# A change to a kernel

A Trainium2 kernel in raw Bass for eight cores. Each change is traced through the code before it is run; then its result is given, and at the end why.

## The inputs

From the reference program:

~~~python
D_MODEL = 2048
BATCH = 4
SEQ = 2048
DEPTH = 1
DEC_BATCH = 128
DEC_SEQ = 4
D_A = D_MODEL // 2
D_B = D_MODEL - D_A
DK = 128
H_A = D_A // DK
DV = D_A // H_A
CONV_W = 3
N_META = 16
CHUNK = 64
D_FF = -(-8 * D_MODEL // (3 * 256)) * 256
ALPHA = (2 * DEPTH) ** 0.25
BETA = (8 * DEPTH) ** -0.25
LN_EPS = 1e-5
RMS_EPS = 1e-6
N_IN = 2 * H_A * DK + 2 * H_A * DV + 3 * D_B
def setup_inputs(seed: int = 0) -> dict:
    key = jax.random.key(seed)
    ks = jax.random.split(key, 24)
    nrm = lambda i, shape: jax.random.normal(ks[i], shape, jnp.float32)
    col_scale = jnp.concatenate([
        jnp.ones((2 * H_A * DK,)),
        jnp.full((H_A * DV,), BETA),
        jnp.ones((H_A * DV + 2 * D_B,)),
        jnp.full((D_B,), BETA),
    ]).astype(jnp.float32)
    return {
        "x_prompt": nrm(0, (BATCH, SEQ, D_MODEL)),
        "x_sample": nrm(1, (DEC_BATCH, DEC_SEQ, D_MODEL)),
        "state_hgrn": 0.5 * nrm(2, (DEPTH, DEC_BATCH, H_A, DK, DV)),
        "state_conv": nrm(3, (DEPTH, DEC_BATCH, CONV_W - 1, D_B)),
        "meta_tokens": nrm(4, (N_META, D_MODEL)),
        "ln0_g": 1.0 + 0.02 * nrm(5, (D_MODEL,)),
        "ln0_b": 0.02 * nrm(6, (D_MODEL,)),
        "w_in": nrm(7, (DEPTH, D_MODEL, N_IN)) * D_MODEL ** -0.5 * col_scale,
        "b_f": 0.1 * nrm(8, (DEPTH, H_A * DK)),
        "lb_param": 0.1 * nrm(9, (DEPTH + 1, H_A * DK)),
        "gnorm_g": 1.0 + 0.02 * nrm(10, (DEPTH, H_A * DV)),
        "conv_w": nrm(11, (DEPTH, CONV_W, D_B)) * CONV_W ** -0.5,
        "w_o": nrm(12, (DEPTH, D_MODEL, D_MODEL)) * D_MODEL ** -0.5 * BETA,
        "ln1_g": 1.0 + 0.02 * nrm(13, (DEPTH, D_MODEL)),
        "ln1_b": 0.02 * nrm(14, (DEPTH, D_MODEL)),
        "w_gate": nrm(15, (DEPTH, D_MODEL, D_FF)) * D_MODEL ** -0.5,
        "w_up": nrm(16, (DEPTH, D_MODEL, D_FF)) * D_MODEL ** -0.5,
        "w_down": nrm(17, (DEPTH, D_FF, D_MODEL)) * D_FF ** -0.5 * BETA,
        "ln2_g": 1.0 + 0.02 * nrm(18, (DEPTH, D_MODEL)),
        "ln2_b": 0.02 * nrm(19, (DEPTH, D_MODEL)),
    }
~~~

## The kernel

This version passes the check below. Parts that the changes do not touch are left out, as marked.

~~~python
import os
import numpy as np
from contextlib import ExitStack
import concourse.bass as bass
import concourse.mybir as mybir
from concourse.bass_utils import run_bass_kernel_spmd
F32 = mybir.dt.float32
BF16 = mybir.dt.bfloat16
AF = mybir.ActivationFunctionType
ALU = mybir.AluOpType
D = 2048
KC = 16
NH = 8
# ... lines 14 to 58 left out
def own_blocks(i):
    if i == 0:
        return [("z", 0), ("q", 0), ("g", 0)]
    if i == NH:
        return [("c", NH - 1), ("x", NH - 1), ("b", NH - 1)]
    return [("z", i), ("c", i - 1), ("x", i - 1), ("g", i), ("q", i), ("b", i - 1)]
OWN_ORDER = [blk for i in range(NH + 1) for blk in own_blocks(i)]
# ... lines 66 to 68 left out
def prev_step(i, kind, gi):
    if i == 0:
        return None
    return (PREV_LAST if i == NH else PREV_STEP).get((kind, gi))
def head_steps(i, kind, gi):
    if i == 0:
        return range(5) if (kind, gi) == ("g", 2) else []
    return [HEAD_STEP[(kind, gi)]] if (kind, gi) in HEAD_STEP and i < NH else []
# ... lines 77 to 124 left out
def weight_units():
# ... lines 126 to 128 left out
    for h in range(NH):
        units.append(("col", 128, "w_in", 1024 + 128 * h))
    for kind, j in OWN_ORDER:
# ... lines 132 to 134 left out
    for kind, g, u in FFN_STEPS:
# ... lines 136 to 149 left out
U_OWN = U_ZP + NH
# ... lines 151 to 182 left out
def build_nc():
    nc = bass.Bass("TRN2", target_bir_lowering=False)
    def din(name, shape):
        return nc.dram_tensor(name, shape, F32, kind="ExternalInput").ap()
    def dout(name, shape):
        return nc.dram_tensor(name, shape, F32, kind="ExternalOutput").ap()
    xo = din("xo", [1024, D]); xs = din("xs", [66, D]); xp = din("xp", [TP, D])
    sh = din("sh", [16, NH, 128, 128]); scin_d = din("sc", [32, 1024])
# ... lines 191 to 197 left out
    s_p = dout("s_p", [NH, 128, 128]); s_s = dout("s_s", [16, NH, 128, 128])
# ... lines 199 to 201 left out
    with es:
# ... lines 203 to 211 left out
        Sf = sb("Sf", [128, NH, 128], F32)
        Sb = sb("Sb", [128, NH, 128], BF16)
# ... lines 214 to 219 left out
        lp = sb("lp", [128, 2, NH], F32)
        Go = sb("Go", [128, NH, 9], F32); Gp = sb("Gp", [128, NH, 9], F32)
        gl = sb("gl", [128, 2, 9], F32); lg8 = sb("lg8", [128, NH], F32)
        C2s = sb("C2s", [128, NH, 16], F32)
# ... lines 224 to 265 left out
        Sin3 = [misc[:, 1024 * i:1024 * (i + 1)].rearrange("p (h v) -> p h v", h=NH) for i in range(4)]
        Sf_flat = Sf[:].rearrange("p h v -> p (h v)")
        hb = [words(16384, 1024).bitcast(BF16), Sf_flat.bitcast(BF16)]
        km3 = Sf_flat[:, 0:512].bitcast(BF16).rearrange("p (h k) -> p h k", h=NH)
        ks_all = mask_pre[:, 0:1024].rearrange("p (h k) -> p h k", h=NH)
# ... lines 271 to 302 left out
        heads = range(NH)
        hg = [(h, g) for h in range(NH) for g in range(3)]
# ... lines 305 to 320 left out
        ps_S = sig("ps_S", [(h, c) for h in range(NH) for c in range(9)])
# ... lines 322 to 334 left out
        a_kv = sig("a_kv", [(h, r) for h in range(NH) for r in range(2)])
        a_S = sig("a_S", [(h, c) for h in range(NH) for c in range(8)])
        a_sc = sig("a_sc", [(h, r) for h in range(NH) for r in range(2)]); a_fin = sig("a_fin", heads)
# ... lines 338 to 360 left out
        for h in range(NH):
# ... lines 362 to 368 left out
        for kind, g, half in FFN_STEPS:
# ... lines 370 to 382 left out
        def tensor_program(e):
# ... lines 384 to 429 left out
            def pre_hook(s):
                kv, tr = pre_pieces(s)
                for h, r in kv:
                    pre_kv(h, r)
                for h, r in tr:
                    pre_T(h, r)
# ... lines 436 to 543 left out
            for h in range(NH):
                w_wait(e, U_ZP + h)
                wv = unit_view(U_ZP + h)
                for gi, (c0, c1) in enumerate(PRE3):
# ... lines 548 to 554 left out
                    pre_hook(s)
            for i in range(NH + 1):
                for nb, (kind, j) in enumerate(own_blocks(i)):
# ... lines 558 to 561 left out
                    for gi, (c0, c1) in enumerate(OWN3):
# ... lines 563 to 571 left out
                        if i == 0:
                            pre_hook(24 + 3 * nb + gi)
# ... lines 574 to 614 left out
            def samp_kv(j):
# ... lines 616 to 620 left out
                for h in range(NH):
# ... lines 622 to 694 left out
        def scalar_program(e):
# ... lines 696 to 756 left out
            def pre_hook(s):
                for h, r in pre_pieces(s)[1]:
                    pre_copy(h, r)
# ... lines 760 to 790 left out
                else:
                    e.wait_ge(a_out.sem, a_out.at[(h - 2, 2)])
                act(g2[h % 2][:, c0:c1], ps[:, gi, 0:c1 - c0], AF.Silu).then_inc(g_si.sem)
            def c_copy(j, gi):
                c0, c1 = OWN3[gi]
                e.wait_ge(c_fm.sem, c_fm.at[(j, gi)])
                if j > 0:
                    e.wait_ge(x_u.sem, x_u.at[(j - 1, 2)])
                act(ct[:, c0:c1], ps[:, gi, 0:c1 - c0], AF.Copy).then_inc(c_ev.sem)
            def u_last(j):
                e.wait_ge(x_t0.sem, x_t0.at[j])
                act(ulast[:, j, :], U[:, 1024:1026], AF.Copy)
                act(ulast_s[:, j, :].rearrange("p (s t) -> p s t", t=2), Us[:, :, 4:6], AF.Copy).then_inc(x_ul.sem)
            def keys_copy(h, r):
                e.wait_ge(a_T.sem, a_T.at[(h, r)])
                if r < 2:
                    if h > 0:
                        e.wait_ge(a_kv.sem, a_kv.at[(h - 1, r)])
                    else:
                        e.wait_ge(ps_kv.sem, ps_kv.at[(7, 2)])
                    ins = act(katok[r].rearrange("p c k -> p (c k)"), psb[:, 3, 0:512], AF.Copy)
                else:
                    ins = act(ks_all[:64, h, :], psb[:64, 3, 0:128], AF.Copy)
                ins.then_inc(a_gk.sem)
            def head_step(h, n):
                if n < 2:
                    keys_copy(h, n)
                elif n == 3:
                    keys_copy(h, 2)
            def square(h, r):
                ncol = 512 if r < 2 else 64
                bank = 6 + r if r < 2 else 5
                e.wait_ge(a_o.sem, a_o.at[(h, r)])
                if r == 2:
                    e.wait_ge(a_r.sem, a_r.at[(h, 0)])
                elif h > 0:
                    e.wait_ge(a_r.sem, a_r.at[(h - 1, 2)])
                act(gsq[r % 2][:, 0:ncol], ps[:, bank, 0:ncol], AF.Square).then_inc(a_sq.sem)
            def rms(h, r):
                ncol = 512 if r < 2 else 64
                e.wait_ge(a_r.sem, a_r.at[(h, r)])
                if r > 0:
                    e.wait_ge(a_on.sem, a_on.at[(h, r - 1)])
                elif h > 0:
                    e.wait_ge(a_on.sem, a_on.at[(h - 1, 2)])
                act(grs[:, 0:ncol], ps[:, 4, 0:ncol], AF.Ln, scale=1.0 / 128.0, bias=RMS_EPS).then_inc(a_lg.sem)
                e.wait_ge(a_lg.sem, a_lg.at[(h, r)])
                act(grs[:, 0:ncol], grs[:, 0:ncol], AF.Exp, scale=-0.5).then_inc(a_rs.sem)
            def prev_head(h, n):
                if n == 2:
                    square(h, 0)
                elif n == 3:
                    square(h, 1)
                elif n == 4:
                    rms(h, 0)
                elif n == 5:
                    square(h, 2)
                elif n >= 6:
                    rms(h, n - 5)
            e.dma_start(out=cst[:], in_=consts_d).then_inc(ld_cst, 16)
            r0 = 0
            for src, n in ((b_f.rearrange("(h p) -> h p", p=128), 8), (gnorm_g.rearrange("(h p) -> h p", p=128), 8),
                           (conv_w.rearrange("i (j p) -> (i j) p", p=128), 24), (lb_param.rearrange("r (h p) -> (r h) p", p=128), 16)):
                e.dma_start(out=vecs[r0:r0 + n, :], in_=src).then_inc(ld_vec, 16)
                r0 += n
            e.dma_start(out=scin, in_=scin_d).then_inc(ld_sc, 16)
            e.wait_ge(lb_d, 1)
            act(oml, oml, AF.Sigmoid).then_inc(lb_a)
            e.wait_ge(sct_t, 1)
            act(scT.rearrange("p j s -> p (j s)"), ps[:, 0, 0:256], AF.Copy).then_inc(sct_a)
            ln0_norm(0)
            ln0_norm(1)
            for t in range(NLN + 4):
                if t + 2 < NLN:
                    ln0_norm(t + 2)
                if t < NLN:
                    ln0_evac(t)
                for n in v_step(t - 1):
                    v_evac(n)
            e.wait_ge(cols_d, 1)
# ... lines 871 to 885 stand in the diff
                        elif kind == "c":
                            c_copy(j, gi)
                        elif kind == "g" and not (i == 0 and gi == 0):
                            if i == 0 and gi == 1:
                                g_silu(0, 0)
                            g_silu(j, gi)
                        elif kind == "q":
                            q_silu(j, gi)
                        if kind == "z" and gi == 2:
                            z_log(j)
                        n = prev_step(i, kind, gi)
                        if n is not None:
                            prev_head(i - 1, n)
                        if (i > 0 and (kind, gi) == ("c", 0) and i < NH) or (i == 0 and (kind, gi) == ("z", 2)):
                            z_exp(i)
                        if kind == "x" and gi == 2:
                            u_last(j)
                        for n in head_steps(i, kind, gi):
                            head_step(i, n)
            for t, (c0, R) in enumerate(OWN_TILES):
                e.wait_ge(ld_r[t], 16)
                act(resid[t][:R], resid[t][:R], AF.Identity, scale=mvs[:R, t, 0:1], bias=mvs[:R, t, 1:2]).then_inc(r_n.sem)
            def ln1_evac(t):
                c0, R = OWN_TILES[t]
                b0 = 4 + 2 * (t % 2)
                e.wait_ge(n_T.sem, n_T.at[t])
                for i in range(2):
                    ins = act(hT[:, 8 * i:8 * i + 8, c0:c0 + R],
                              psb[:, b0 + i, :].rearrange("p (k t) -> p k t", t=128)[:, :, 0:R], AF.Copy)
                ins.then_inc(n_ea.sem)
            for t in range(9):
                q, R = t % 4, OWN_TILES[t][1]
                rstd(sm_[q], mv_[q], R, n_mv, n_lg, n_rs, t)
                e.wait_ge(n_rs.sem, n_rs.at[t])
                act(sm_[q][:R, 1:2], sm_[q][:R, 3:4], AF.Copy, scale=sm_[q][:R, 0:1]).then_inc(n_nb.sem)
                e.wait_ge(n_nb.sem, n_nb.at[t])
                act(resid[t][:R], resid[t][:R], AF.Identity, scale=sm_[q][:R, 0:1], bias=sm_[q][:R, 1:2]).then_inc(n_xn.sem)
                if t >= 4:
                    ln1_evac(t - 4)
            def silu_gate(m):
                c0, c1 = H_GROUPS[gu_block(m % 6)[0]]
                n = c1 - c0
                e.wait_ge(f_gu.sem, f_gu.at[m])
                if m >= 2:
                    e.wait_ge(f_ac.sem, f_ac.at[m - 2])
                act(sgt[m % 2][:, 0:n], ps[:, 0 if m % 2 == 0 else 2, 0:n], AF.Silu).then_inc(f_sg.sem)
            for m in range(12 * NFG):
                silu_gate(m)
                if m < 2:
                    ln1_evac(5 + 2 * m)
                    ln1_evac(6 + 2 * m)
                if m == 7:
                    e.wait_ge(f_t1, 1)
                    act(cout2, ps[:2, 6:8, :].rearrange("p b c -> p (b c)"), AF.Copy).then_inc(f_c1)
                elif m == 9:
                    e.wait_ge(f_t2, 1)
                    e.wait_ge(st_c, 16)
                    act(cout, ps[:32, 6:8, :].rearrange("p b c -> p (b c)"), AF.Copy).then_inc(f_c2)
            for t in range(9):
                q, R = t % 4, OWN_TILES[t][1]
                rstd(sm_[q], mv_[q], R, y_mv, y_lg, y_rs, t)
                e.wait_ge(y_rs.sem, y_rs.at[t])
                act(sm_[q][:R, 1:2], sm_[q][:R, 3:4], AF.Copy, scale=sm_[q][:R, 0:1]).then_inc(y_nb.sem)
                e.wait_ge(y_nb.sem, y_nb.at[t])
                for a0, a1 in LN2_PARTS[t]:
                    act(resid[t][:R, a0:a1], resid[t][:R, a0:a1], AF.Identity,
                        scale=sm_[q][:R, 0:1], bias=sm_[q][:R, 1:2]).then_inc(y_xn.sem)
        def vector_program(e):
            def tensor(out, in0, in1, op):
                return e.tensor_tensor(out=out, in0=in0, in1=in1, op=op)
            def scalar(out, in0, s1, op0, s2=None, op1=None):
                if op1 is None:
                    return e.tensor_scalar(out=out, in0=in0, scalar1=s1, scalar2=None, op0=op0)
                return e.tensor_scalar(out=out, in0=in0, scalar1=s1, scalar2=s2, op0=op0, op1=op1)
            def fused(out, in0, s, in1, op0, op1):
                return e.scalar_tensor_tensor(out=out, in0=in0, scalar=s, in1=in1, op0=op0, op1=op1)
            def ln0_stats(t):
                q, R = t % 4, LN_ROWS[t]
                e.wait_ge(ld_x[t % 3], 16 * (t // 3 + 1))
                for i in range(4):
# ... lines 966 to 995 left out
            def pre_keys(h):
                e.wait_ge(pz_e.sem, pz_e.at[h])
                if h >= 2:
                    e.wait_ge(ps_t.sem, ps_t.at[(h - 2, 2)])
                fused(kap[h % 2][:, 0:16], sgp[h % 2][:, 0:16], oml[:, h:h + 1], bp[h % 2][:, 0:16], ALU.mult, ALU.mult)
                fused(kap[h % 2][:, 16:TP], sgp[h % 2][:, 16:TP], omlf[:, h:h + 1], bp[h % 2][:, 16:TP],
                      ALU.mult, ALU.mult).then_inc(pz_ka.sem)
# ... lines 1003 to 1014 left out
            def pre_hook(s):
                for h, r in pre_pieces(s)[0]:
                    pre_state(h, r)
# ... lines 1018 to 1080 left out
            def head_out(h, r):
                ncol = 512 if r < 2 else 64
                bank = 6 + r if r < 2 else 5
                t0 = OC + 512 * r if r < 2 else SC
                e.wait_ge(a_rs.sem, a_rs.at[(h, r)])
                if (h, r) != (0, 0):
                    e.wait_ge(a_out.sem, a_out.at[(h, r - 1) if r > 0 else (h - 1, 2)])
                tensor(gon[:, 0:ncol], ps[:, bank, 0:ncol], grs[:, 0:ncol], ALU.mult).then_inc(a_on.sem)
                e.wait_ge(a_on.sem, a_on.at[(h, r)])
                e.wait_ge(g_si.sem, g_si.at[(h, 2)])
                fused(aT[:, h, t0:t0 + ncol], gon[:, 0:ncol], gn[:, h:h + 1], g2[h % 2][:, t0:t0 + ncol],
                      ALU.mult, ALU.mult).then_inc(a_out.sem)
            def prev_head(h, n):
                if n < 2:
                    mask(h, n)
                elif n == 3:
                    mask(h, 2)
                elif n == 4:
                    head_out(h, 0)
                elif n >= 6:
                    head_out(h, n - 5)
            def conv_in(j, gi):
                c0, c1 = OWN3[gi]
                c1p = min(c1, SC)
                e.wait_ge(x_fm.sem, x_fm.at[(j, gi)])
                if gi == 0:
                    e.wait_ge(c_ev.sem, c_ev.at[(j, 2)])
                    if j > 0:
                        e.wait_ge(x_ul.sem, x_ul.at[j - 1])
                ins = tensor(U[:, c0:c1p], ps[:, gi, 0:c1p - c0], ct[:, c0:c1p], ALU.mult)
                if gi == 2:
                    ins = tensor(Us[:, :, 2:6], ps[:, 2, SC - c0:TO - c0].rearrange("p (s t) -> p s t", t=4),
                                 ct[:, SC:TO].rearrange("p (s t) -> p s t", t=4), ALU.mult)
                ins.then_inc(x_u.sem)
            def conv_taps(j):
                cvs = cv[:, 1024:1088].rearrange("p (s t) -> p s t", t=4)
                e.tensor_copy(out=Us[:, :, 0:2], in_=scT[:, j, :].rearrange("p (s t) -> p s t", t=2)).then_inc(x_t0.sem)
                e.wait_ge(x_t0.sem, x_t0.at[j])
                e.wait_ge(x_u.sem, x_u.at[(j, 2)])
                if j > 0:
                    e.wait_ge(b_y.sem, b_y.at[(j - 1, 2)])
                scalar(cv[:, 0:1024], U[:, 2:1026], cw[:, j, 2:3], ALU.mult).then_inc(x_t1.sem)
                e.wait_ge(x_t1.sem, x_t1.at[j])
                fused(cv[:, 0:1024], U[:, 1:1025], cw[:, j, 1:2], cv[:, 0:1024], ALU.mult, ALU.add).then_inc(x_t2.sem)
                scalar(cvs, Us[:, :, 2:6], cw[:, j, 2:3], ALU.mult).then_inc(x_s0.sem)
                e.wait_ge(x_t2.sem, x_t2.at[j])
                fused(cv[:, 0:1024], U[:, 0:1024], cw[:, j, 0:1], cv[:, 0:1024], ALU.mult, ALU.add)
                e.wait_ge(x_s0.sem, x_s0.at[j])
                fused(cvs, Us[:, :, 1:5], cw[:, j, 1:2], cvs, ALU.mult, ALU.add).then_inc(x_s1.sem)
                e.wait_ge(x_s1.sem, x_s1.at[j])
                fused(cvs, Us[:, :, 0:4], cw[:, j, 0:1], cvs, ALU.mult, ALU.add).then_inc(x_cv.sem)
            def conv_out(j, gi):
                c0, c1 = OWN3[gi]
                a, b = max(c0, OC), min(c1, SC)
                e.wait_ge(b_fm.sem, b_fm.at[(j, gi)])
                e.wait_ge(x_cv.sem, x_cv.at[j])
                ins = tensor(aT[:, 8 + j, a:b], ps[:, gi, a - c0:b - c0], cv[:, a - 2:b - 2], ALU.mult)
                if gi == 2:
                    ins = tensor(aT[:, 8 + j, SC:SC + 64], ps[:, 2, SC - c0:TO - c0], cv[:, 1024:1088], ALU.mult)
                ins.then_inc(b_y.sem)
            e.wait_ge(vec_t, 1)
            e.tensor_copy(out=bfr, in_=ps[:, 1, 0:8])
            e.tensor_copy(out=gn, in_=ps[:, 1, 8:16])
            for i in range(3):
                e.tensor_copy(out=cw[:, :, i], in_=ps[:, 1, 16 + 8 * i:24 + 8 * i])
            e.tensor_copy(out=lp[:].rearrange("p r h -> p (r h)"), in_=ps[:, 1, 40:56]).then_inc(vec_c)
            e.wait_ge(ld_cst, 16)
            e.tensor_copy(out=identb[:], in_=ident)
            e.wait_ge(vec_c, 1)
            scalar(bfneg, bfr, -1.0, ALU.mult)
            tensor(oml, lp[:, 1, :], lp[:, 0, :], ALU.subtract).then_inc(lb_d)
            e.wait_ge(lb_a, 1)
            scalar(omlf, oml, flag, ALU.mult).then_inc(omlf_d)
            scalar(noml, oml, -1.0, ALU.mult)
            e.wait_ge(omlf_d, 1)
            scalar(nomlf, omlf, -1.0, ALU.mult).then_inc(cols_d)
            ln0_stats(0)
            for t in range(1, NLN):
                ln0_stats(t)
                ln0_gain(t - 1)
# ... lines 1161 to 1180 stand in the diff
                                conv_taps(j)
                        elif kind == "b":
                            conv_out(j, gi)
                        if i > 0 and kind == "c" and gi == 1 and i < NH:
                            z_keys(i)
# ... lines 1186 to 1192 stand in the diff
                        if kind == "q" and gi == 2:
                            q_scale(i)
                        for n in head_steps(i, kind, gi):
                            head_step(i, n)
            def wo_add(m):
                n, t = m // 9, m % 9
                R = OWN_TILES[t][1]
                rs = resid[t][:R, 512 * n:512 * (n + 1)]
                e.wait_ge(wo_fm.sem, wo_fm.at[m])
                if n == 0:
                    e.wait_ge(r_b.sem, r_b.at[t])
                tensor(rs, rs, ps[:R, wo_bank(m), :], ALU.add).then_inc(wo_ad.sem)
            def wo_stats(m):
                n, t = m // 9, m % 9
                R = OWN_TILES[t][1]
                e.wait_ge(wo_ad.sem, wo_ad.at[m])
                return e.bn_stats(out=stn[:R, t, n, :], in_=resid[t][:R, 512 * n:512 * (n + 1)])
            def ln1_gain(t):
                R = OWN_TILES[t][1]
                e.wait_ge(n_xn.sem, n_xn.at[t])
                tensor(resid[t][:R], resid[t][:R], lnA[:R], ALU.mult).then_inc(n_g.sem)
            e.wait_ge(ld_B, 32)
            scalar(lnB, lnB, ALPHA, ALU.mult).then_inc(ln_sc)
            e.wait_ge(ld_A, 32)
            for t, (c0, R) in enumerate(OWN_TILES):
                rt = resid[t]
                e.wait_ge(r_n.sem, r_n.at[t])
                tensor(rt[:R], rt[:R], lnA[:R], ALU.mult).then_inc(r_g.sem)
                if t >= 3:
                    wo_add(t - 3)
            for m in range(6, 27):
                wo_add(m)
                wo_stats(m - 6)
            for m in range(21, 27):
                wo_stats(m)
            e.wait_ge(ld_A, 48)
            for t, (c0, R) in enumerate(OWN_TILES):
# ... lines 1230 to 1241 stand in the diff
                if j > 0:
                    e.wait_ge(u_kv.sem, u_kv.at[j - 1])
                scalar(km3[:64], ks_all[:64, :, :], sel[:64, j:j + 1], ALU.mult).then_inc(u_km.sem)
                e.wait_ge(ld_s3[sl], 16 * (j // 4 + 1))
                tensor(Sin3[sl], Sin3[sl], C2s[:, :, j:j + 1].broadcast_to([128, NH, 128]), ALU.mult).then_inc(u_de.sem)
            def samp_add(j):
                sl = j % 4
                e.wait_ge(u_kv.sem, u_kv.at[j])
                e.wait_ge(u_de.sem, u_de.at[j])
                tensor(Sin3[sl], Sin3[sl], ps[:, 6:8, :].rearrange("p b (h v) -> p (b h) v", v=128), ALU.add).then_inc(u_S.sem)
            def gate_up(g, u):
                for x in range(6):
                    gi, bb = gu_block(x)
                    c0, c1 = H_GROUPS[gi]
                    m = 12 * g + 6 * u + x
                    e.wait_ge(f_sg.sem, f_sg.at[m])
                    if x == 0 and u == 0 and g >= 2:
                        e.wait_ge(f_dn.sem, f_dn.at[dn_first(g - 2) + 35])
                    tensor(actT[g % 2][:, 2 * u + bb, c0:c1], sgt[m % 2][:, 0:c1 - c0], ps[:, 2 * (m % 2) + 1, 0:c1 - c0],
                           ALU.mult).then_inc(f_ac.sem)
                    if m + 1 in SAMP_STEPS:
                        if m + 1 == SAMP_STEPS[0]:
                            e.wait_ge(n_T.sem, n_T.at[8])
                        samp_scale(SAMP_STEPS.index(m + 1))
                    if m in SAMP_STEPS:
                        samp_add(SAMP_STEPS.index(m))
            def add_down(m, n, t):
                R = OWN_TILES[t][1]
                rs = resid[t][:R, 512 * n:512 * (n + 1)]
                e.wait_ge(f_dn.sem, f_dn.at[m])
                if m < 36:
                    e.wait_ge(n_bf.sem, n_bf.at[t])
                    fused(rs, rs, ALPHA, ps[:R, dn_bank(m), :], ALU.mult, ALU.add).then_inc(f_ad.sem)
                else:
                    tensor(rs, rs, ps[:R, dn_bank(m), :], ALU.add).then_inc(f_ad.sem)
            def ln2_stats(m, n, t):
                R = OWN_TILES[t][1]
                e.wait_ge(f_ad.sem, f_ad.at[m])
                return e.bn_stats(out=stt_[t % 4][:R, n, :], in_=resid[t][:R, n * 512:(n + 1) * 512])
            def ln2_gain(t):
                R = OWN_TILES[t][1]
                for i, (a0, a1) in enumerate(LN2_PARTS[t]):
                    e.wait_ge(y_xn.sem, y_xn.at[t + i])
                    tensor(resid[t][:R, a0:a1], resid[t][:R, a0:a1], lnA[:R, a0:a1], ALU.mult).then_inc(y_g.sem)
            def down(g):
                if g > 0:
                    e.wait_ge(f_ad.sem, f_ad.at[dn_first(g) - 1])
                for x in range(36):
                    n, t = dn_tile(x, False)
                    add_down(dn_first(g) + x, n, t)
            def down_last():
                first = dn_first(NFG - 1)
                e.wait_ge(f_ad.sem, f_ad.at[first - 1])
                e.wait_ge(ld_A, 64)
                for t in range(9):
                    q, R, m = t % 4, OWN_TILES[t][1], first + 4 * t
                    add_down(m, 0, t)
                    for n in range(1, 4):
# ... lines 1300 to 1311 stand in the diff
                    e.wait_ge(y_g.sem, y_g.at[8 + i])
                    tensor(resid[8][:64, a0:a1], resid[8][:64, a0:a1], lnB[:64, a0:a1], ALU.add).then_inc(y_bl.sem)
            for kind, g, u in FFN_STEPS:
                if kind == "gu":
                    gate_up(g, u)
                elif g < NFG - 1:
                    down(g)
                else:
                    down_last()
        def gpsimd_program(e):
            def load_units(a, b):
                for u in range(a, b):
                    kind, width, name, o = UNITS[u]
                    for last in UNIT_USES[u][1]:
                        done, key = unit_done[last]
                        e.wait_ge(done.sem, done.at[key])
                    if kind == "pair":
                        for i, name in enumerate(("w_gate", "w_up")):
                            e.dma_start(out=unit_view(u)[:, i], in_=mats[name][:, o:o + width].rearrange("(k p) c -> p k c", p=128)
                                        ).then_inc(w_ld[unit_slot(u)], 16)
                        continue
                    src = mats[name][:, o:o + width] if kind == "col" else mats[name][o:o + 256, :]
                    e.dma_start(out=unit_view(u), in_=src.rearrange("(k p) c -> p k c", p=128)).then_inc(w_ld[unit_slot(u)], 16)
            def ln1_bias(t):
                R = OWN_TILES[t][1]
                e.wait_ge(n_g.sem, n_g.at[t])
                if t == 1:
                    e.wait_ge(st_sp, 16)
                if t >= 2:
                    e.wait_ge(n_T.sem, n_T.at[t - 2])
                e.tensor_tensor(out=hb[t % 2][:R], in0=resid[t][:R], in1=lnB[:R], op=ALU.add).then_inc(n_b.sem)
            def ln1_resid(t):
                R = OWN_TILES[t][1]
                e.tensor_tensor(out=resid[t][:R], in0=resid[t][:R], in1=lnB[:R], op=ALU.add).then_inc(n_bf.sem)
            def ln0_bias(t):
                R = LN_ROWS[t]
                e.wait_ge(ln_g.sem, ln_g.at[t])
                if t == 0:
                    e.wait_ge(ld_B, 16)
                if t >= 2:
                    e.wait_ge(ln_T.sem, ln_T.at[t - 2])
                e.tensor_tensor(out=hb0[t % 2][:R], in0=xst[t % 3][:R], in1=lnB[:R], op=ALU.add).then_inc(ln_b.sem)
            def load_states(h):
                if h >= 2:
                    e.wait_ge(a_o.sem, a_o.at[(h - 2, 2)])
                e.dma_start(out=S0b[h % 2], in_=sh[:, h].rearrange("j k v -> k j v")).then_inc(ld_si[h % 2], 16)
            load_units(0, U_ZP + 1)
            e.memset(mask_own[:], 1.0).then_inc(masks)
            e.memset(mask_pre[:], 1.0).then_inc(masks)
            e.wait_ge(masks, 2)
            e.memset(mask_own[:, OC:OC + 1024].rearrange("p (c t) -> p c t", t=128)[:, :, 0:1], 0.0)
            e.memset(mask_own[:, SC:SC + 64].rearrange("p (c t) -> p c t", t=4)[:, :, 0:1], 0.0)
            e.memset(mask_own[:, 0:1], 0.0).then_inc(masks)
            e.memset(mask_pre[:, 16:TP].rearrange("p (c t) -> p c t", t=128)[:, :, 0:1], 0.0)
            e.memset(mask_pre[:, 0:1], 0.0).then_inc(masks)
            for t in range(NLN):
                ln0_bias(t)
            load_units(U_ZP + 1, U_OWN + 3)
            load_states(0)
            for n, (kind, j) in enumerate(OWN_ORDER):
                if n >= 3:
                    load_units(U_OWN + n, U_OWN + n + 1)
                    if kind == "c" and j + 1 < NH:
                        load_states(j + 1)
            load_units(U_WO, U_WO + 3)
            e.wait_ge(b_fm.sem, b_fm.at[(7, 2)])
            load_units(U_WO + 3, U_WO + 6)
            e.wait_ge(ln_sc, 1)
            for t, (c0, R) in enumerate(OWN_TILES):
                e.wait_ge(r_g.sem, r_g.at[t])
                e.tensor_tensor(out=resid[t][:R], in0=resid[t][:R], in1=lnB[:R], op=ALU.add).then_inc(r_b.sem)
            load_units(U_WO + 6, U_GROWN)
            e.wait_ge(ld_B, 48)
            for t in range(5):
                ln1_bias(t)
            e.wait_ge(wo_fm.sem, wo_fm.at[35])
            load_units(U_GROWN, U_GROWN + 2)
            for t in range(5, 9):
                ln1_bias(t)
            load_units(U_GROWN + 2, U_GROWN + 4)
# ... lines 1392 to 1489 left out
def kernel(x_prompt, x_sample, state_hgrn, state_conv, meta_tokens, ln0_g, ln0_b,
# ... lines 1491 to 1528 left out
    hp = np.zeros((1, 4, NH, 128, 128), np.float32)
    cp = np.zeros((1, 4, 2, 1024), np.float32)
    hs = np.zeros((1, 128, NH, 128, 128), np.float32)
# ... lines 1532 to 1542 left out
~~~

## The check

Each version is built for the chip and then run in the instruction-level simulator with its race detector on. The run must end, and the outputs must be finite and agree with the reference within bounds. A version can fail by a data race, a semaphore race, a deadlock, NaN or inf, wrong values, a read of memory that it has not written, or a refusal by the build. The simulator fills memory that was never written with NaN and refuses most reads of bytes that still belong to an earlier tile.

## Change 1, to the kernel above

~~~diff
--- before.py
+++ after.py
@@ -871,15 +871,18 @@
             for P in range(4):
                 for x in range(6):
                     pre_sigmoid(2 * P + x // 3, x % 3)
-                    pre_hook(6 * P + x)
+                    if x >= 2:
+                        pre_hook(6 * P + x)
                 pre_log(2 * P)
                 pre_log(2 * P + 1)
+                pre_hook(6 * P + 6)
                 pre_exp(2 * P)
+                pre_hook(6 * P + 7)
                 pre_exp(2 * P + 1)
             for i in range(NH + 1):
                 for nb, (kind, j) in enumerate(own_blocks(i)):
                     for gi in range(3):
-                        if i == 0:
+                        if i == 0 and nb + gi > 1:
                             pre_hook(24 + 3 * nb + gi)
                         if kind == "z":
                             z_sigmoid(j, gi)
@@ -1161,20 +1164,19 @@
             ln0_gain(NLN - 1)
             e.wait_ge(masks, 4)
             for P in range(4):
-                for x in range(6):
+                for x in range(2, 6):
                     pre_hook(6 * P + x)
-                    if P > 0 and x == 1:
-                        pre_keys(2 * P - 1)
                 pre_gate(2 * P)
+                pre_hook(6 * P + 6)
                 pre_gate(2 * P + 1)
                 pre_keys(2 * P)
+                pre_hook(6 * P + 7)
+                pre_keys(2 * P + 1)
             for i in range(NH + 1):
                 for nb, (kind, j) in enumerate(own_blocks(i)):
                     for gi in range(3):
-                        if i == 0:
+                        if i == 0 and nb + gi > 1:
                             pre_hook(24 + 3 * nb + gi)
-                            if (kind, gi) == ("z", 1):
-                                pre_keys(7)
                         if kind == "x":
                             conv_in(j, gi)
                             if gi == 2:
@@ -1186,7 +1188,7 @@
                         n = prev_step(i, kind, gi)
                         if n is not None:
                             prev_head(i - 1, n)
-                        if kind == "z" and gi == 2:
+                        if (i, kind, gi) == (0, "z", 2) or (0 < i < NH and (kind, gi) == ("c", 0)):
                             z_gate(i)
                         if i == 0 and (kind, gi) == ("q", 0):
                             z_keys(0)
@@ -1230,12 +1232,13 @@
                 q = t % 4
                 wo_add(27 + t)
                 wo_stats(27 + t).then_inc(n_bn.sem)
-                if t > 0:
-                    ln1_gain(t - 1)
                 e.wait_ge(n_bn.sem, n_bn.at[t])
                 e.bn_aggr(out=mv_[q][:R, :], in_=stn[:R, t].rearrange("p a b -> p (a b)")).then_inc(n_ag.sem)
                 e.wait_ge(n_ag.sem, n_ag.at[t])
                 scalar(sm_[q][:R, 3:4], mv_[q][:R, 0:1], -1.0, ALU.mult).then_inc(n_mv.sem)
+                if t > 1:
+                    ln1_gain(t - 2)
+            ln1_gain(7)
             ln1_gain(8)
             def samp_scale(j):
                 sl = j % 4
@@ -1300,12 +1303,12 @@
                         add_down(m + n, n, t)
                         ln2_stats(m + n - 1, n - 1, t)
                     ln2_stats(m + 3, 3, t).then_inc(y_bn.sem)
-                    if t > 0:
-                        ln2_gain(t - 1)
                     e.wait_ge(y_bn.sem, y_bn.at[t])
                     e.bn_aggr(out=mv_[q][:R, :], in_=stt_[q][:R].rearrange("p a b -> p (a b)")).then_inc(y_ag.sem)
                     e.wait_ge(y_ag.sem, y_ag.at[t])
                     scalar(sm_[q][:R, 3:4], mv_[q][:R, 0:1], -1.0, ALU.mult).then_inc(y_mv.sem)
+                    if t > 0:
+                        ln2_gain(t - 1)
                 ln2_gain(8)
                 e.wait_ge(ld_B, 64)
                 for i, (a0, a1) in enumerate(LN2_PARTS[8]):
~~~

### Trace

1. The diff, hunk by hunk.
 - Scalar, pre loop: `pre_hook(6*P+x)` runs only for x >= 2. Hooks 6P+6 and 6P+7 now run around the two `pre_exp` calls. This touches `pre_copy` pieces and their semaphores.
 - Scalar, own loop at i = 0: the hook is guarded by `nb + gi > 1`.
 - Vector, pre loop: x runs over 2..5, hook 6P+6 follows `pre_gate(2P)`, hook 6P+7 follows `pre_keys(2P)`, and `pre_keys(2P+1)` moves here. This touches kap, bp, sgp and `pre_state` pieces.
 - Vector, own loop: the same guard `nb + gi > 1`, and `pre_keys(7)` leaves ("z", 1).
 - Vector: `z_gate(i)` for 0 < i < 8 moves from ("z", 2) to ("c", 0).
 - Vector, LN1: `ln1_gain` lags two tiles and comes after the `n_mv` increment; `ln1_gain(7)` is added after the loop. This touches resid, mv_, sm_.
 - Vector, LN2: `ln2_gain(t-1)` comes after the `y_mv` increment.
 The tensor program is not altered.

2. Hook numbers on scalar and vector, old code: P = 0 gives 0..5, P = 1 gives 6..11, P = 2 gives 12..17, P = 3 gives 18..23. The own loop at i = 0 has nb = 0, 1, 2 and gi = 0, 1, 2, so it gives 24..32. The total is 33 hooks, each once.
 New pre loop: P = 0 gives 2, 3, 4, 5, 6, 7; P = 1 gives 8..13; P = 2 gives 14..19; P = 3 gives 20, 21, 22, 23, 24, 25. The sequence 2..25 is in order with no gap.
 Hooks 0 and 1 vanish. In the old vector code `pre_keys(0)` came after hook 5, so no key of head 0 existed at hooks 0 and 1. Transposes and kv products follow the keys, so those two hooks hold no piece that the old order could have served.

3. The own loop under `nb + gi > 1`, by hand:
 - (0,0): 0, skipped, hook 24, already run at P = 3.
 - (0,1): 1, skipped, hook 25, already run.
 - (0,2): 2, run, hook 26.
 - (1,0): 1, skipped, hook 24 + 3 = 27.
 - (1,1): 2, run, hook 28.
 - (1,2): 29; (2,0): sum 2, run, 30; (2,1): 31; (2,2): 32.
 Hook 27 is therefore run by neither scalar nor vector. The hook number is 3*nb + gi, whereas the guard adds nb + gi. The tensor program still has `if i == 0: pre_hook(24 + 3 * nb + gi)`, so it runs hook 27.

4. Does hook 27 hold any piece? The body of `pre_pieces` is left out, so this is bounded from printed lines. There are pieces (h, r) for 8 heads and r = 0..2, so 24 transposes and 24 kv products.
 In the old code `pre_keys(6)` is issued after hook 23 and `pre_keys(7)` after hook 25. In the new code scalar hook 24 stands before `pre_exp(6)` and hook 25 before `pre_exp(7)`. `pre_keys(h)` waits `pz_e.at[h]`, so for the new order to work hook 24 can hold no transpose copy of head 6, and hook 25 none of head 7.
 Heads 6 and 7 then have most of their six transposes, and their kv products, in hooks 25..32. `keys_copy(0, r)` for r < 2 waits `ps_kv.at[(7, 2)]` and head 0 steps run at ("g", 2), step 32, so all must end by then. A pace of one piece per step, three per head, ending at 31 or 32, puts a transpose and a kv of head 6 in hook 27. An earlier pace of 3h + r + 6 would put (7, 0) there. An empty hook 27 would need a hole in the middle of the busiest stretch. The table itself is unseen, so this is strong but not certain.

5. What follows if hook 27 holds transpose (h, r) and some kv? The tensor queue runs `pre_kv` and then `pre_T` in hook 27. Scalar never issues `pre_copy(h, r)` and vector never issues `pre_state` for the kv piece.
 The `sig` semaphores are counted: `.at[key]` is a position in a list. One missing increment leaves each later increment one below its position.
 On tensor, at the hook that multiplies the skipped piece, `pre_kv(h, r)` must wait for the copy of its keys. The next copy on scalar, for the following transpose, could supply the count; but within `pre_hook` the kv loop stands before the transpose loop. If that kv shares its hook with, or precedes, the next transpose, the tensor engine waits on a copy whose transpose is behind it in the same queue. The cycle is tensor kv, scalar copy, tensor transpose.
 The wait lines of `pre_kv` are left out. Even if that wait slips through on a later count, the totals stay short: `ps_S` has 72 entries (8 heads by 9), and a skipped `pre_state` omits its share, so a later wait on the final entries cannot be met. Either path stops the run.

6. Could the missing work only yield wrong values? That would need no later wait on a full count of copies or states. The states of the prefix feed Sf and Sb for the own heads, and cross-engine reads in raw Bass need waits. A hang is met before any output.

7. Remaining places. Hook 6P+7 and `pre_keys(2P+1)`: it waits `ps_t.at[(2P-1, 2)]`. Tensor reaches hooks 6P+6 and 6P+7 after only two projections of the next P, for which the banks were already read by earlier `pre_sigmoid` calls, since all sigmoids of P precede. Tensor is not held by a sigmoid that scalar has yet to issue. At P = 0 the wait is absent for h < 2. No cycle shows in printed lines, given the piece pacing of step 4.

8. `z_gate(i)` at ("c", 0): order (z, c, x, ...) puts ("c", 0) right after ("z", 2). Scalar `z_log(i)` is at ("z", 2), before; scalar `z_exp(i)` is at ("c", 0), after `prev_head`. Vector `z_keys(i)` is at ("c", 1). At i = 8 there is no z and the condition excludes it; at i = 0 the call stays at ("z", 2). Each i from 0 to 7 is called once, and this closes.

9. LN1: does `bn_aggr(t)` overwrite mv_[t % 4] while scalar still reads tile t - 4? Iteration t - 1 ended with `ln1_gain(t - 3)`, which waits `n_xn.at[t - 3]`; that covers t - 4. For t = 4, `n_xn` of tile 1 has been waited. Gains: t = 2..8 give 0..6, then 7 and 8, each once and in order. Scalar's `ln1_evac(t-4)` needs gain t - 4, issued at vector iteration t - 2. Closed.

10. LN2: before `bn_aggr(t)` the last wait is `y_xn.at` of tile t - 2, which covers t - 4. Gains 0..7 in the loop, then 8. Moving the gain behind `y_mv` only releases scalar sooner. Closed.

11. Weighing. The LN and `z_gate` moves hold. The guard `nb + gi > 1` drops hook 27 on two engines while the tensor engine keeps it, and that stretch carries heads 6 and 7. The forecast is that the engines stop waiting on each other around the end of the prefix phase. The remaining chance of a pass rests on hook 27 being empty in the unseen table.

Verdict before the run: it deadlocks (chance of passing: 5 in 100).

### Result

The version deadlocked.

~~~text
DeadlockException: Deadlock detected!
simulate(): machine quiescent with 5 timeline(s) still parked — deadlock:
  Core 0: PE waits for ACT, ACT waits for PE.
  Core 0: PE is stuck at I-2301 (EventSemaphore, just before kernel.py:427): ps_gk (Sem154) is 19 and must be >= 20. ACT I-13891 (Activation, kernel.py:697) would add 1, but comes 2 instructions after I-13889, where ACT is stuck; 3 more instructions would add to it.
  Core 0: ACT is stuck at I-13889 (EventSemaphore, just before kernel.py:697): ps_t (Sem153) is 20 and must be >= 21. PE I-2309 (Matmult, kernel.py:416) would add 1, but comes 8 instructions after I-2301, where PE is stuck; 3 more instructions would add to it.
  Core 0: PL is stuck at I-18024 (EventSemaphore, just before kernel.py:1337): q_fm (Sem165) is 2 and must be >= 3. PE I-2326 (Matmult, kernel.py:569) would add 1, but comes 25 instructions after I-2301, where PE is stuck; 21 more instructions would add to it.
  Core 0: SP is stuck at I-18377 (EventSemaphore, just before kernel.py:1418): q_a (Sem176) is 0 and must be >= 8. DVE I-15576 (TensorTensor, kernel.py:958) would add 1, but comes 15 instructions after I-15561, where DVE is stuck; 7 more instructions would add to it.
  Core 0: DVE is stuck at I-15561 (EventSemaphore, just before kernel.py:964): ps_kv (Sem155) is 19 and must be >= 20. PE I-2306 (Matmult, kernel.py:427) would add 1, but comes 5 instructions after I-2301, where PE is stuck; 4 more instructions would add to it.
~~~

## Trying a fix

Steps 3 and 5 found this: hook 27 runs on PE alone. The message's counts agree: ACT's `ps_gk` can reach only 19 + 1 + 3 = 23 of 24, whereas PE's `ps_t` (20 + 1 + 3) and `ps_kv` (19 + 1 + 4) both reach 24. Both guards must test `3 * nb + gi`.

~~~diff
--- before.py
+++ after.py
@@ -883,5 +883,5 @@
                 for nb, (kind, j) in enumerate(own_blocks(i)):
                     for gi in range(3):
-                        if i == 0 and nb + gi > 1:
+                        if i == 0 and 3 * nb + gi > 1:
                             pre_hook(24 + 3 * nb + gi)
                         if kind == "z":
@@ -1176,5 +1176,5 @@
                 for nb, (kind, j) in enumerate(own_blocks(i)):
                     for gi in range(3):
-                        if i == 0 and nb + gi > 1:
+                        if i == 0 and 3 * nb + gi > 1:
                             pre_hook(24 + 3 * nb + gi)
                         if kind == "x":
~~~

With `3 * nb + gi > 1` only hooks 24 and 25, already run at P = 3, are skipped, and hooks 26 to 32 run once on both engines. The missing copy returns, so `ps_gk` can reach 24. No new wait or buffer is added. What remains is a race or cycle from the moved `z_gate`, key or layer-norm calls that the deadlock hid; the printed waits appear to close those, so a pass is likely. Chance of passing: 90 in 100.

The patched version passed the check.

The run confirms the count repair: the engines no longer park, and the moved calls pass with it; a chip was not tried. It is a cure that drops no overlap and no part of the change. The vector hunk was not tested alone. "Both guards must test `3 * nb + gi`" is too strict: `nb > 0 or gi > 1` skips the same two hooks. No other printed guard has the slip.

## Why change 1 failed

The rule, from the code and the message, is that each piece needs its partner's issue: a `sig` wait is met by count, so one call left out on scalar or vector shifts every later position. Here PE's kv wait needs a 20th count of `ps_gk`, while the copy that would give it waits on ACT for the 21st transpose, which stands behind that kv in PE's queue. The message shows the missing copy; it does not show the `pre_state` missing on vector, which follows from the guard alone. Before the change all three engines took hooks 24 to 32 under the same plain `if i == 0:`, which kept their calls matched. A chip would hang too: the Trainium skill's page "Debugging Trainium Hangs" names unsatisfiable semaphore waits as a cause (not run).

The trace in hindsight. Steps 3 and 5 decided it. Step 4's "An earlier pace of 3h + r + 6 would put (7, 0) there" is right as arithmetic but names a pace that cannot hold: it puts (6, 0) at 18 + 6 = 24, which the same step excludes, and the message makes the dropped copy the 20th, not the 22nd, which (7, 0) would be in head order. The result settles that hook 27 is not empty. Step 10's "the last wait is `y_xn.at` of tile t - 2" is false as worded, since the wait for `y_bn.at[t]` stands between that wait and `bn_aggr(t)`; the wait on `y_xn` still comes before, so its conclusion holds. Steps 4 and 5 rested on the left-out piece table and `pre_kv`; step 7 also assumed unseen bank waits. The patched version keeps the moves of steps 8 to 10, and its pass agrees with them.

To carry over. When a guard skips loop trips already run elsewhere, check that it skips exactly the flat indices already run, for which a test of the same index that the call uses is the plainest form, and list the calls on every engine that shares the schedule, so that each piece is issued once by each.
